# Completion waits on the Pool engine around the neighbourhood-head operand splits in attention

A Trainium2 kernel in raw Bass, reviewed for correctness before it was run.

## The reference

~~~python
import math
import jax, jax.numpy as jnp
from jax import lax
import numpy as np
D_MODEL = 1024
BATCH = 1
SEQ = 512
DEPTH = 2
GRID_W = 64
CTX_LEN = 256
MLA_HEADS = 8
MLA_NOPE = 64
MLA_ROPE = 32
MLA_QK = MLA_NOPE + MLA_ROPE
MLA_V = 64
MLA_Q_RANK = 768
MLA_KV_RANK = 256
MLA_WIDTH = MLA_HEADS * MLA_V
MLA_SCALE = 1.0 / math.sqrt(MLA_QK)
NA_HEADS = 4
NA_HEAD_DIM = 64
NA_WIDTH = NA_HEADS * NA_HEAD_DIM
NA_WIN_R = 8
NA_WIN_C = 16
NA_SCALE = 1.0 / math.sqrt(NA_HEAD_DIM)
POOL_WINDOWS = (2, 4, 8, 16)
POOL_GROUPS = 4
POOL_GROUP_DIM = 64
POOL_WIDTH = POOL_GROUPS * POOL_GROUP_DIM
MIX_WIDTH = MLA_WIDTH + NA_WIDTH + POOL_WIDTH
IN_COLS = MLA_Q_RANK + MLA_KV_RANK + MLA_ROPE + 3 * NA_WIDTH + POOL_WIDTH
D_FF = 2816
N_MOD = 9
ROPE_BASE = 10000.0
Q_BLOCK = 128
EPS = 1e-6
kernel_name = "hybrid_mla_natten_pool_macaron_dit"
def rms_norm(x, gain=None):
    xf = x.astype(jnp.float32)
    y = xf * lax.rsqrt(jnp.mean(xf * xf, axis=-1, keepdims=True) + EPS)
    if gain is not None:
        y = y * gain.astype(jnp.float32)
    return y.astype(x.dtype)
def modulate(h, shift, scale):
    return h * (1.0 + scale) + shift
def swiglu(h, w_gate, w_up, w_down):
    return (jax.nn.silu(h @ w_gate) * (h @ w_up)) @ w_down
def split_cols(z):
    sizes = (MLA_Q_RANK, MLA_KV_RANK, MLA_ROPE, NA_WIDTH, NA_WIDTH, NA_WIDTH, POOL_WIDTH)
    idx, acc = [], 0
    for s in sizes[:-1]:
        acc += s
        idx.append(acc)
    return jnp.split(z, idx, axis=-1)
def axial_rope_tables(n_tok):
    t = jnp.arange(n_tok, dtype=jnp.int32)
    row = (t // GRID_W).astype(jnp.float32)
    col = (t % GRID_W).astype(jnp.float32)
    axis_dim = MLA_ROPE // 2
    inv_freq = ROPE_BASE ** (-jnp.arange(0, axis_dim, 2, dtype=jnp.float32) / axis_dim)
    ar = row[:, None, None] * inv_freq
    ac = col[:, None, None] * inv_freq
    return (jnp.cos(ar), jnp.sin(ar), jnp.cos(ac), jnp.sin(ac))
def rotate(x, cos, sin):
    h = x.shape[-1] // 2
    x1, x2 = x[..., :h], x[..., h:]
    cos = cos.astype(x.dtype)
    sin = sin.astype(x.dtype)
    return jnp.concatenate([x1 * cos - x2 * sin, x1 * sin + x2 * cos], axis=-1)
def axial_rope(x, cos_r, sin_r, cos_c, sin_c):
    a = MLA_ROPE // 2
    return jnp.concatenate([rotate(x[..., :a], cos_r, sin_r), rotate(x[..., a:], cos_c, sin_c)], axis=-1)
def attend(q, k, v, scale):
    s = jnp.einsum('bqhd,bkhd->bhqk', q, k).astype(jnp.float32) * scale
    p = jax.nn.softmax(s, axis=-1).astype(v.dtype)
    return jnp.einsum('bhqk,bkhd->bqhd', p, v)
def blocked_attention(q, k, v, scale):
    B, N, H, Dk = q.shape
    nb = N // Q_BLOCK
    qb = q.reshape(B, nb, Q_BLOCK, H, Dk).transpose(1, 0, 2, 3, 4)
    out = lax.map(lambda qi: attend(qi, k, v, scale), qb)
    return out.transpose(1, 0, 2, 3, 4).reshape(B, N, H, v.shape[-1])
def mla_qkv(cq_in, ckv_in, kr_in, g_cq, w_q_up, g_ckv, w_kv_up, g_q, g_k, rope):
    B, N, _ = cq_in.shape
    q = (rms_norm(cq_in, g_cq) @ w_q_up).reshape(B, N, MLA_HEADS, MLA_QK)
    kv = (rms_norm(ckv_in, g_ckv) @ w_kv_up).reshape(B, N, MLA_HEADS, MLA_NOPE + MLA_V)
    k_nope, v = kv[..., :MLA_NOPE], kv[..., MLA_NOPE:]
    k_rope = jnp.broadcast_to(kr_in[:, :, None, :], (B, N, MLA_HEADS, MLA_ROPE))
    k = jnp.concatenate([k_nope, k_rope], axis=-1)
    q = rms_norm(q, g_q)
    k = rms_norm(k, g_k)
    if rope is not None:
        q = jnp.concatenate([q[..., :MLA_NOPE], axial_rope(q[..., MLA_NOPE:], *rope)], axis=-1)
        k = jnp.concatenate([k[..., :MLA_NOPE], axial_rope(k[..., MLA_NOPE:], *rope)], axis=-1)
    return q, k, v
def na_qkv(q_in, k_in, v_in, g_q, g_k):
    B, N, _ = q_in.shape
    shp = (B, N, NA_HEADS, NA_HEAD_DIM)
    return (rms_norm(q_in.reshape(shp), g_q), rms_norm(k_in.reshape(shp), g_k), v_in.reshape(shp))
def neighborhood_attention(q, k, v, k_ctx, v_ctx, rpb, rows):
    B, S, H, D = q.shape
    kr = min(NA_WIN_R, rows)
    kc = NA_WIN_C
    qg = q.reshape(B, rows, GRID_W, H, D)
    kg = k.reshape(B, rows, GRID_W, H, D)
    vg = v.reshape(B, rows, GRID_W, H, D)
    col = jnp.arange(GRID_W)
    col_start = jnp.clip(col - kc // 2, 0, GRID_W - kc)
    col_idx = col_start[:, None] + jnp.arange(kc)
    col_off = col_idx - col[:, None] + (NA_WIN_C - 1)
    def one_row(r):
        r0 = jnp.clip(r - kr // 2, 0, rows - kr)
        kblk = lax.dynamic_slice_in_dim(kg, r0, kr, axis=1)
        vblk = lax.dynamic_slice_in_dim(vg, r0, kr, axis=1)
        kn = kblk[:, :, col_idx]
        vn = vblk[:, :, col_idx]
        qr = lax.dynamic_index_in_dim(qg, r, axis=1, keepdims=False)
        row_off = r0 + jnp.arange(kr) - r + (NA_WIN_R - 1)
        bias = rpb[:, row_off[None, :, None], col_off[:, None, :]]
        s_loc = jnp.einsum('bwhd,brwkhd->bhwrk', qr, kn).astype(jnp.float32) * NA_SCALE
        s_loc = (s_loc + bias.astype(jnp.float32)).reshape(B, H, GRID_W, kr * kc)
        s_ctx = jnp.einsum('bwhd,bchd->bhwc', qr, k_ctx).astype(jnp.float32) * NA_SCALE
        p = jax.nn.softmax(jnp.concatenate([s_loc, s_ctx], axis=-1), axis=-1).astype(v.dtype)
        p_loc = p[..., :kr * kc].reshape(B, H, GRID_W, kr, kc)
        p_ctx = p[..., kr * kc:]
        return (jnp.einsum('bhwrk,brwkhd->bwhd', p_loc, vn)
                + jnp.einsum('bhwc,bchd->bwhd', p_ctx, v_ctx))
    out = lax.map(one_row, jnp.arange(rows))
    return out.transpose(1, 0, 2, 3, 4).reshape(B, S, H, D)
def multiscale_pool(u, w_pool, pool_scale):
    B, N, _ = u.shape
    uf = u.astype(jnp.float32)
    cs = jnp.concatenate([jnp.zeros((B, 1, POOL_WIDTH), jnp.float32), jnp.cumsum(uf, axis=1)], axis=1)
    t = jnp.arange(N)
    outs = []
    for g, w in enumerate(POOL_WINDOWS):
        lo = jnp.clip(t - w // 2, 0, N)
        hi = jnp.clip(t + w // 2, 0, N)
        seg = cs[:, :, g * POOL_GROUP_DIM:(g + 1) * POOL_GROUP_DIM]
        cnt = (hi - lo).astype(jnp.float32)[None, :, None]
        outs.append((seg[:, hi] - seg[:, lo]) / cnt - uf[..., g * POOL_GROUP_DIM:(g + 1) * POOL_GROUP_DIM])
    pooled = jnp.stack(outs, axis=2).astype(u.dtype)
    y = jnp.einsum('bngc,gcd->bngd', pooled, w_pool)
    return y.reshape(B, N, POOL_WIDTH) * pool_scale
def token_mixing(hx, hc, w_in, g_cq, w_q_up, g_ckv, w_kv_up, g_mla_q, g_mla_k,
                 g_na_q, g_na_k, na_rpb, w_pool, pool_scale, w_out, rope, rows, need_ctx):
    B, S, _ = hx.shape
    C = hc.shape[1]
    zx = split_cols(hx @ w_in)
    zc = split_cols(hc @ w_in)
    qa_x, ka_x, va_x = mla_qkv(zx[0], zx[1], zx[2], g_cq, w_q_up, g_ckv, w_kv_up, g_mla_q, g_mla_k, rope)
    qa_c, ka_c, va_c = mla_qkv(zc[0], zc[1], zc[2], g_cq, w_q_up, g_ckv, w_kv_up, g_mla_q, g_mla_k, None)
    ya_x = blocked_attention(qa_x, jnp.concatenate([ka_c, ka_x], axis=1),
                             jnp.concatenate([va_c, va_x], axis=1), MLA_SCALE).reshape(B, S, MLA_WIDTH)
    qb_x, kb_x, vb_x = na_qkv(zx[3], zx[4], zx[5], g_na_q, g_na_k)
    qb_c, kb_c, vb_c = na_qkv(zc[3], zc[4], zc[5], g_na_q, g_na_k)
    yb_x = neighborhood_attention(qb_x, kb_x, vb_x, kb_c, vb_c, na_rpb, rows).reshape(B, S, NA_WIDTH)
    yc_x = multiscale_pool(zx[6], w_pool, pool_scale)
    out_x = jnp.concatenate([ya_x, yb_x, yc_x], axis=-1) @ w_out
    if not need_ctx:
        return out_x, None
    ya_c = attend(qa_c, ka_c, va_c, MLA_SCALE).reshape(B, C, MLA_WIDTH)
    yb_c = attend(qb_c, kb_c, vb_c, NA_SCALE).reshape(B, C, NA_WIDTH)
    yc_c = multiscale_pool(zc[6], w_pool, pool_scale)
    out_c = jnp.concatenate([ya_c, yb_c, yc_c], axis=-1) @ w_out
    return out_x, out_c
def setup_inputs(seed: int = 0) -> dict:
    key = jax.random.key(seed)
    ks = jax.random.split(key, 24)
    f32 = jnp.float32
    L = DEPTH
    def nrm(k, shape, s):
        return jax.random.normal(k, shape, f32) * s
    return {
        "x": nrm(ks[0], (BATCH, SEQ, D_MODEL), 1.0),
        "c": nrm(ks[1], (BATCH, D_MODEL), 1.0),
        "ctx": nrm(ks[2], (BATCH, CTX_LEN, D_MODEL), 1.0),
        "c_ctx": nrm(ks[3], (D_MODEL,), 1.0),
        "w_mod": nrm(ks[4], (L, D_MODEL, N_MOD * D_MODEL), 0.5 * D_MODEL ** -0.5),
        "b_mod": nrm(ks[5], (L, N_MOD * D_MODEL), 0.02),
        "w_ffn_gate": nrm(ks[6], (L, 2, D_MODEL, D_FF), D_MODEL ** -0.5),
        "w_ffn_up": nrm(ks[7], (L, 2, D_MODEL, D_FF), D_MODEL ** -0.5),
        "w_ffn_down": nrm(ks[8], (L, 2, D_FF, D_MODEL), D_FF ** -0.5),
        "w_in": nrm(ks[9], (L, D_MODEL, IN_COLS), D_MODEL ** -0.5),
        "g_cq": 1.0 + nrm(ks[10], (L, MLA_Q_RANK), 0.05),
        "w_q_up": nrm(ks[11], (L, MLA_Q_RANK, MLA_HEADS * MLA_QK), MLA_Q_RANK ** -0.5),
        "g_ckv": 1.0 + nrm(ks[12], (L, MLA_KV_RANK), 0.05),
        "w_kv_up": nrm(ks[13], (L, MLA_KV_RANK, MLA_HEADS * (MLA_NOPE + MLA_V)), MLA_KV_RANK ** -0.5),
        "g_mla_q": 1.0 + nrm(ks[14], (L, MLA_QK), 0.05),
        "g_mla_k": 1.0 + nrm(ks[15], (L, MLA_QK), 0.05),
        "g_na_q": 1.0 + nrm(ks[16], (L, NA_HEAD_DIM), 0.05),
        "g_na_k": 1.0 + nrm(ks[17], (L, NA_HEAD_DIM), 0.05),
        "na_rpb": nrm(ks[18], (L, NA_HEADS, 2 * NA_WIN_R - 1, 2 * NA_WIN_C - 1), 0.1),
        "w_pool": nrm(ks[19], (L, POOL_GROUPS, POOL_GROUP_DIM, POOL_GROUP_DIM), POOL_GROUP_DIM ** -0.5),
        "pool_scale": 1.0 + nrm(ks[20], (L, POOL_WIDTH), 0.05),
        "w_out": nrm(ks[21], (L, MIX_WIDTH, D_MODEL), MIX_WIDTH ** -0.5),
    }
def reference(x, c, ctx, c_ctx, w_mod, b_mod, w_ffn_gate, w_ffn_up, w_ffn_down, w_in,
              g_cq, w_q_up, g_ckv, w_kv_up, g_mla_q, g_mla_k, g_na_q, g_na_k, na_rpb,
              w_pool, pool_scale, w_out):
    B, S, D = x.shape
    rows = S // GRID_W
    rope = axial_rope_tables(S)
    xc = ctx
    for l in range(DEPTH):
        last = l == DEPTH - 1
        mx = (jax.nn.silu(c) @ w_mod[l] + b_mod[l]).reshape(B, N_MOD, 1, D)
        mc = (jax.nn.silu(c_ctx) @ w_mod[l] + b_mod[l]).reshape(1, N_MOD, 1, D)
        x = x + 0.5 * mx[:, 2] * swiglu(modulate(rms_norm(x), mx[:, 0], mx[:, 1]),
                                        w_ffn_gate[l, 0], w_ffn_up[l, 0], w_ffn_down[l, 0])
        xc = xc + 0.5 * mc[:, 2] * swiglu(modulate(rms_norm(xc), mc[:, 0], mc[:, 1]),
                                          w_ffn_gate[l, 0], w_ffn_up[l, 0], w_ffn_down[l, 0])
        yx, yc = token_mixing(modulate(rms_norm(x), mx[:, 3], mx[:, 4]),
                              modulate(rms_norm(xc), mc[:, 3], mc[:, 4]),
                              w_in[l], g_cq[l], w_q_up[l], g_ckv[l], w_kv_up[l], g_mla_q[l], g_mla_k[l],
                              g_na_q[l], g_na_k[l], na_rpb[l], w_pool[l], pool_scale[l], w_out[l],
                              rope, rows, not last)
        x = x + mx[:, 5] * yx
        x = x + 0.5 * mx[:, 8] * swiglu(modulate(rms_norm(x), mx[:, 6], mx[:, 7]),
                                        w_ffn_gate[l, 1], w_ffn_up[l, 1], w_ffn_down[l, 1])
        if not last:
            xc = xc + mc[:, 5] * yc
            xc = xc + 0.5 * mc[:, 8] * swiglu(modulate(rms_norm(xc), mc[:, 6], mc[:, 7]),
                                              w_ffn_gate[l, 1], w_ffn_up[l, 1], w_ffn_down[l, 1])
    return x
_drawn_inputs = setup_inputs
def setup_inputs(seed=0):
    import zlib
    import numpy as np
    out = dict(_drawn_inputs(seed))
    spreads = {}
    factors = {'ctx': 3.042,
     'g_cq': 8.0,
     'g_ckv': 8.0,
     'g_mla_q': 8.0,
     'g_mla_k': 8.0,
     'g_na_q': 8.0,
     'g_na_k': 8.0,
     'na_rpb': 25.055,
     'pool_scale': 5.949}
    for name, (base, spread) in spreads.items():
        noise = np.random.default_rng([zlib.crc32(name.encode()), seed]).standard_normal(out[name].shape)
        drawn = base * np.exp(spread * noise) if base else spread * noise
        out[name] = __import__('jax').numpy.asarray(drawn.astype(out[name].dtype))
    for name, factor in factors.items():
        out[name] = (out[name] * factor).astype(out[name].dtype)
    return out
~~~

## The kernel before

This version failed with a data race:

~~~text
RaceCondition: Serialization hazard (Pool instruction with Q7 core 0 writing SBUF partitions 64-79 then Pool instruction with Q7 core 4 writing SBUF partitions 64-79): the earlier instruction is Pool instruction #131 and engine Pool is only synchronized with Pool instructions through #129 when the current instruction issues; two Q7 cores both reading, or both writing, the same 16 SBUF partitions at the same time can corrupt data and hang the Pool engine (seen on trn2 hardware). Make the Pool engine wait for the earlier instruction's completion before it issues the current one.
Earlier instruction:
I-1434 :  PL TensorTensor wait:S[a_hi]>=18 out=[dt.float32r@qs_lo0_154_set+49152:[[768, 64], [1, 768]]] in=[dt.float32@na_f_135_set:[[3072, 64], [1, 768]], dt.float32@qs_hi0_153_set:[[768, 64], [1, 768]]] op=AluOpType.subtract 
Current instruction:
I-1437 :  PL TensorTensor wait:S[a_hi]>=19 out=[dt.float32r@vn_both0_139_set+64:[[1536, 128], [128, 12], [1, 64]]] in=[dt.float32@vn_f_136_set:[[1536, 128], [256, 6], [1, 128]], dt.float32@vn_both0_139_set:[[1536, 128], [128, 12], [1, 64]]] op=AluOpType.subtract  update:S[a_lo]++1
~~~

Parts that the change does not touch are left out, as marked.

~~~python
from contextlib import ExitStack
import numpy as np
import concourse.bass as bass
from concourse import mybir
F32 = mybir.dt.float32
F32R = mybir.dt.float32r
ALU = mybir.AluOpType
ACT = mybir.ActivationFunctionType
AX_X = mybir.AxisListType.X
P = 128
D_MODEL = 1024
KD = D_MODEL // P
SEQ, CTX = 512, 256
TOK = SEQ + CTX
PARTS = ((0, SEQ), (SEQ, TOK))
DEPTH = 2
GRID_W = 64
MLA_HEADS, NOPE, ROPE, V_DIM = 8, 64, 32, 64
QK = NOPE + ROPE
Q_RANK, KV_RANK = 768, 256
MLA_SCALE = QK ** -0.5
NA_HEADS, NA_DIM, WIN_R, WIN_C = 4, 64, 8, 16
NA_WIDTH = NA_HEADS * NA_DIM
NA_SCALE = NA_DIM ** -0.5
POOL_G = 4
D_FF = 2816
N_MOD = 9
MOD_TILES = N_MOD * KD
EPS = 1e-6
NEG = -1.0e30
C_Q, C_KV, C_KR = 0, Q_RANK, Q_RANK + KV_RANK
C_QN = C_KR + ROPE
C_KN, C_VN, C_POOL = C_QN + NA_WIDTH, C_QN + 2 * NA_WIDTH, C_QN + 3 * NA_WIDTH
ROWS = SEQ // GRID_W
COLS = P // ROWS
COL_GROUPS = GRID_W // COLS
NEAR = [(0, 2), (0, 3), (1, 4), (2, 4)]
BIAS_FIRST = [0, 2 * P, 2 * P, 5 * P]
BIAS_COLS = 7 * P
STATS = 6
V_BMOD, V_GCQ, V_GCKV, V_PSC, V_GQ, V_GK, V_GNQ, V_GNK = 0, 72, 78, 80, 82, 83, 84, 85
PAD = 8
POOLW = PAD + CTX + PAD + SEQ + PAD
MIX_ORDER = [("pool", 0), ("cq", 0), ("cq", 1), ("cq", 2), ("wpool", 0), ("pool", 1), ("cq", 3), ("cq", 4), ("cq", 5),
             ("wpool", 1), ("ckv", 0), ("ckv", 1)]
MIX_COL = {"pool": C_POOL, "cq": C_Q, "ckv": C_KV}
# ... lines 47 to 51 left out
MIX_FEATURES = _n
# ... lines 53 to 59 left out
UNITS = [units_of(l) for l in range(DEPTH)]
KQ, KKV = Q_RANK // P, KV_RANK // P
HALF_Q = MLA_HEADS // 2 * QK
KV_COLS = MLA_HEADS * (NOPE + V_DIM)
VN_PITCH = NA_WIDTH + ROPE
WREG = 2 * 2304
PIECES = [("qn", KD, 2560, NA_WIDTH, c * P, P) for c in range(2)] + [("kn", KD, 0, NA_WIDTH, c * P, P) for c in range(2)] + \
# ... lines 67 to 69 left out
MIX_TILES = [x for x in MIX_ORDER if x[0] != "wpool"]
T_P = len(MIX_TILES)
T_WO = T_P + len(PIECES)
PIECE_OF = {"qn": (0, 2, 2560, NA_WIDTH, NA_WIDTH, KD), "kn": (2, 4, 0, NA_WIDTH, NA_WIDTH, KD),
            "vn": (4, 7, 2304, VN_PITCH, VN_PITCH, KD), "q0": (7, 9, 0, HALF_Q, HALF_Q, KQ),
            "q1": (9, 11, 2304, HALF_Q, HALF_Q, KQ), "kv": (11, 13, 0, KV_COLS, KV_COLS, KKV)}
SPLIT_AT = {("qn", 0, 0): 2, ("qn", 0, 1): 3, ("kn", 0, 0): 4, ("kn", 0, 1): 5, ("kn", 0, 2): 6, ("vn", 0, 0): 7,
            ("vn", 0, 1): 8, ("q", 0, 0): 9, ("q", 0, 1): 10, ("q", 1, 0): 11, ("q", 1, 1): 12}
REGION_AFTER = {2: ("ckv", 1), 4: "qn", 7: "kn", 9: "vn", 11: "q0"}
FF_PLAN = [[(4, 0), (0, 3), (0, 3), (0, 3)]] * 4
WIDTHS = []
FF_T0, FF_O0, MIX_T0, MIX_O0, FF_STAGES = [], [], [], [], []
N_START = SEQ // P + CTX // P + 2
# ... lines 83 to 102 left out
N_TILES, O_END = len(WIDTHS), _o
F_TILES = D_FF // P
PITCH = KQ * HALF_Q // 2
SLOT_AT = [0, PITCH * 4, 2 * PITCH * 4, 3 * PITCH * 4, (2 * PITCH + WREG) * 4, (3 * PITCH + WREG) * 4, 44544]
RAW_AT = [18432, 36352]
ORDER = [1, 3, 5, 6, 2, 0, 4]
LOW_NO = [0, 1, 3, 2, 4, 5, 6]
SUM_NO = {1: 1, 2: 2, 4: 3, 5: 4}
# ... lines 111 to 148 left out
START_MOD = 2 * KD
MOD_GROUP = 4
PAIR_PLACES = [(p, up, h) for p in range(3) for up in range(2) for h in range(2) if (p, up, h) != (2, 1, 1)] + [(2, 1, 2), (2, 1, 3)]
# ... lines 152 to 161 left out
DOT_PLAN = _dot_plan()
DOT_ORDER = [("up", 0, i, h) for i in range(4) for h in range(2)]
# ... lines 164 to 166 left out
def program(nc, x, c, ctx_in, c_ctx, w_mod, w_mod_rows, b_mod, w_gate, w_up, w_down, w_in, g_cq, w_q_up, g_ckv, w_kv_up,
            g_mla_q, g_mla_k, g_na_q, g_na_k, na_rpb, w_pool, pool_scale, w_out,
            k_ident, k_cos, k_sin, k_invcnt, out):
    with ExitStack() as ctx:
        def sem(name):
            return ctx.enter_context(nc.semaphore(name))
# ... lines 173 to 228 left out
        na_st = sb("na_st", [P, 3, NA_WIDTH], F32, "scratch", TOK * 4)
        sqk = sb("sqk", [P, 2, MLA_HEADS * NOPE], F32, "scratch", 0)
        q_f = sb("q_f", [P, MLA_HEADS, TOK], F32, "harea", 0)
        x_grid = xT[:, :, 0:SEQ].rearrange("p k (g r c) -> p k r g c", g=COL_GROUPS, r=ROWS)
        k_f = sb("k_f", [P, MLA_HEADS, TOK], F32, "harea", KD * TOK * 4)
        q_st = sb("q_st", [P, 3, HALF_Q], F32, "harea", KD * TOK * 4)
        turned = sb("turned", [P, 2, MLA_HEADS // 2 * ROPE], F32, "harea", (KD * TOK + 3 * HALF_Q) * 4)
        k_st = sb("k_st", [P, 3, MLA_HEADS * QK], F32, "wring", hi_at + 2304 * 4)
        RQ, RK = Q_RANK // P, KV_RANK // P
        cq_hi = sb("cq_hi", [P, RQ, TOK], F32R, "sarea", 0)
# ... lines 239 to 244 left out
        vn_f = sb("vn_f", [P, TOK // P, NA_WIDTH], F32, "sarea", na_at + 4 * TOK * 4)
        v_both = sb("v_both", [P, TOK // P, MLA_HEADS, 2 * V_DIM], F32R, "sarea", 0)
        y_f = sb("y_f", [P, 6, TOK], F32, "harea", KD * TOK * 4)
        vn_both = [sb(f"vn_both{i}", [P, TOK // P, 2, 2 * NA_DIM], F32R, at, off * TOK * 4)
# ... lines 249 to 258 left out
        prob = sb("prob", [P, 3, TOK], F32, "wring", 8 * TOK * 4)
        att_set = [[sb(n, [P, TOK], F32R, at, off * TOK * 4) for n, at, off in places]
                   for places in ((("qs_hi0", "sarea", 8), ("qs_lo0", "sarea", 9), ("ks_hi0", "sarea", 10),
                                   ("ks_lo0", "sarea", 11)),
# ... lines 263 to 279 left out
        kr_tmp = sb("kr_tmp", [P, SEQ // P, ROPE], F32)
        u_stat = sb("u_stat", [P, 2, 4, MLA_HEADS], F32)
        c_stat = sb("c_stat", [P, 7, 8], F32)
        stat = sb("stat", [P, STATS, 3], F32)
        nstat = sb("nstat", [P, 2, TOK // P], F32)
        ident = sb("ident", [P, P], F32)
        ones = sb("ones", [P, P], F32)
        eps = sb("eps", [P, 1], F32)
        mod_first = sb("mod_first", [P, KD, START_MOD * P], F32, "sarea", 0)
        mod_rows = sb("mod_rows", [P, MOD_GROUP * P], F32, "harea", KD * TOK * 4)
        crows = sb("crows", [P, P], F32, "scratch", 3 * TOK * 4)
        vrows = sb("vrows", [P, DEPTH, P], F32, "sarea", START_MOD * KD * P * 4)
        vecs = sb("vecs", [P, DEPTH, P], F32)
        vecs_half = sb("vecs_half", [P, DEPTH, P], F32)
        cs = sb("cs", [P, KD, 2], F32)
        mod = sb("mod", [P, DEPTH * MOD_TILES, 2], F32)
        mv = sb("mv", [P, 3, KD, 2], F32)
        pair = [ctx.enter_context(nc.psum_tensor(f"pair{i}", [P, 1024], F32)) for i in range(2)]
        pmid = ctx.enter_context(nc.psum_tensor("pmid", [P, 1024], F32))
        psum2 = ctx.enter_context(nc.psum_tensor("psum2", [P, 1024], F32))
        x_loaded, const_loaded = [sem(f"x_loaded{i}") for i in range(TOK // P)], sem("const_loaded")
        c_loaded, c_turned = sem("c_loaded"), sem("c_turned")
        vec_zero, vec_loaded = sem("vec_zero"), sem("vec_loaded")
        gain_scaled = sem("gain_scaled")
        const_set, cs_ready, vec_half_ready = sem("const_set"), sem("cs_ready"), sem("vec_half_ready")
        w_loaded = [sem("w_loaded0"), sem("w_loaded1")]
        w_hi_done, w_lo_done = sem("w_hi_done"), sem("w_lo_done")
        acc_done = sem("acc_done")
        acc_free = [sem("acc_free0"), sem("acc_free1")]
        mod_loaded, mod_step = [sem("mod_loaded0"), sem("mod_loaded1")], sem("mod_step")
        cs_spread, cs_rows_done = sem("cs_spread"), sem("cs_rows_done")
        mod_first_loaded = [sem(f"mod_first_loaded{k}") for k in range(KD)]
        mod_zeroed, mod_done, mod_row_copied = sem("mod_zeroed"), sem("mod_done"), sem("mod_row_copied")
        mod_turned, mod_started = sem("mod_turned"), sem("mod_started")
        mv_ready = sem("mv_ready")
        gate_ready = sem("gate_ready")
        n_sq, n_acc, n_sum, n_std, n_rstd = (sem(f"n_{k}") for k in ("sq", "acc", "sum", "std", "rstd"))
        n_t, n_hi, n_lo = (sem(f"n_{k}") for k in ("t", "hi", "lo"))
        n_spread, n_whole, n_lo_pool = (sem(f"n_{k}") for k in ("spread", "whole", "lo_pool"))
        n_unit, rows_squared = sem("n_unit"), sem("rows_squared")
        tail_done, tail_read = sem("tail_done"), sem("tail_read")
        s_hi_done = sem("s_hi_done")
        table_loaded, turn_ready = sem("table_loaded"), sem("turn_ready")
        inv_loaded = sem("inv_loaded")
        wp_zeroed, wp_done, wp_read = (sem(f"wp_{k}") for k in ("zeroed", "done", "read"))
        wp_hi_done, wp_lo_done = sem("wp_hi_done"), sem("wp_lo_done")
        pads_set, pool_step, pool_hi_done, pool_lo_done = (
            sem(n) for n in ("pads_set", "pool_step", "pool_hi_done", "pool_lo_done"))
        c_sq, c_added, c_hi, c_sum, c_read, c_root = (sem(f"c_{k}") for k in ("sq", "added", "hi", "sum", "read", "root"))
        u_sq, u_sum, u_std, u_rec, u_t = (sem(f"u_{k}") for k in ("sq", "sum", "std", "rec", "t"))
        k_summed, k_refined, v_done, v_free = sem("k_summed"), sem("k_refined"), sem("v_done"), sem("v_free")
        kr_out, kr_sq, kr_sum, kr_turn = (sem(f"kr_{k}") for k in ("out", "sq", "sum", "turn"))
        q_part, q_turned, k_roped = sem("q_part"), sem("q_turned"), sem("k_roped")
        ev_dve, ev_act = sem("ev_dve"), sem("ev_act")
        w_loaded_pool = sem("w_loaded_pool")
        a_hi, a_lo, v_hi_done = sem("a_hi"), sem("a_lo"), sem("v_hi_done")
        a_s, a_max, a_exp, a_rsum, a_copied, a_t, a_pth, a_ptl, a_pv, a_out = (
            sem(f"a_{k}") for k in ("s", "max", "exp", "rsum", "copied", "t", "pth", "ptl", "pv", "out"))
        a_added, na_stacked = sem("a_added"), sem("na_stacked")
        bias_hi_done, bias_lo_done, ident_ready = sem("bias_hi_done"), sem("bias_lo_done"), sem("ident_ready")
        tt_loaded = [sem("tt_loaded0"), sem("tt_loaded1")]
        y_hi_done, y_lo_done, y_last_done = sem("y_hi_done"), sem("y_lo_done"), sem("y_last_done")
        s_lo_done = sem("s_lo_done")
        raw_loaded = [sem("raw_loaded0"), sem("raw_loaded1")]
        g_prod, g_hi, g_lo, g_sum, g_copied, g_comb, g_silu, g_mul = (
            sem(f"g_{k}") for k in ("prod", "hi", "lo", "sum", "copied", "comb", "silu", "mul"))
        t_summed, t_hi_done, t_lo_done = (sem(f"t_{k}") for k in ("summed", "hi_done", "lo_done"))
        out_turned, out_copied, out_stored = (sem(f"out_{k}") for k in ("turned", "copied", "stored"))
        def load(eng, t, src, dst):
            if not (t.stride == 0 and t.const < 2):
                eng.wait_ge(w_lo_done, t.n(-1))
            eng.dma_start(dst, src).then_inc(w_loaded[t.odd], 16)
        def split_hi(eng, t, w, done, raw=w_raw):
            if w == 0:
                return
            if done is not None:
                eng.wait_ge(acc_done, done.n(1))
            eng.wait_ge(w_loaded[t.odd], t.half(1, 16))
            eng.activation(w_hi[:, t.odd, 0:w], raw[:, t.odd, 0:w], ACT.Copy).then_inc(w_hi_done, 1)
        def split_lo(eng, t, w, raw=w_raw):
            if w == 0:
                return
            eng.wait_ge(w_hi_done, t.n(1))
            eng.tensor_tensor(w_lo[:, t.odd, 0:w], raw[:, t.odd, 0:w], w_hi[:, t.odd, 0:w].bitcast(F32),
                              ALU.subtract).then_inc(w_lo_done, 1)
        def read_out(o):
            return o.half(1)
        def product(eng, t, o, chunks, lhs, rhs, cols, at=lambda a: a):
            products(eng, [(t, o, lhs)], chunks, rhs, cols, None, at)
        def products(eng, outs, chunks, rhs, cols, before_chunk=None, at=lambda a: a, late=0):
            for t, o, lhs in outs:
                if t is not None:
                    eng.wait_ge(w_hi_done, t.n(1))
                eng.wait_ge(acc_free[o.odd], o.half())
                for turn in (range(chunks - late), range(chunks - late, chunks)):
                    for k in turn:
                        if before_chunk:
                            before_chunk(k)
                        wh = lhs(k)[0]
                        for a, b in cols:
                            (rh, rl), dst = rhs(k, a, b), pair[o.odd][0:wh.shape[-1], at(a):at(a) + b - a]
                            eng.matmul(dst, wh, rl, start=k == 0, stop=False)
                            eng.matmul(dst, wh, rh, start=False, stop=False)
                    if t is not None and 0 in turn:
                        eng.wait_ge(w_lo_done, t.n(1))
                    for k in turn:
                        wl = lhs(k)[1]
                        for a, b in cols:
                            rh, dst = rhs(k, a, b)[0], pair[o.odd][0:wl.shape[-1], at(a):at(a) + b - a]
                            last = eng.matmul(dst, wl, rh, start=False, stop=k == chunks - 1)
                last.then_inc(acc_done, 1)
        def wtile(t, per=P):
            return lambda k: (w_hi[:, t.odd, k * per:(k + 1) * per], w_lo[:, t.odd, k * per:(k + 1) * per])
        def h_moving(k, a, b):
# ... lines 394 to 420 left out
        def pool_chunks(n):
            return sum(1 for i in range(n) if on_pool(i))
        def wait_low(eng, n):
            if n - pool_chunks(n):
# ... lines 425 to 465 left out
        SUM_AT = TOK
# ... lines 467 to 567 left out
        def part_products(eng, o, chunks, lhs, rhs, a, b, before=None, done=None):
            for k in range(chunks):
                if before:
                    before(k)
                part_product(eng, o, k, lhs, rhs, a, b, k == 0, k == chunks - 1, done)
        def part_product(eng, o, k, lhs, rhs, a, b, first, end, done):
            (wh, wl), (rh, rl), dst = lhs(k), rhs(k, a, b), pair[o.odd][:, a:b]
            eng.matmul(dst, wh, rh, start=first, stop=False)
            eng.matmul(dst, wh, rl, start=False, stop=False)
            last = eng.matmul(dst, wl, rh, start=False, stop=end)
# ... lines 578 to 724 left out
        X_NORM = {}
# ... lines 726 to 753 left out
        MOD_STRIPE = P // (START_MOD // MOD_GROUP)
# ... lines 755 to 766 left out
        def dots_before(inst):
            return sum(sum(DOT_PLAN[n].values()) for n in range(inst))
        def dots_at(inst, place):
            first = dots_before(inst)
            for at in DOT_ORDER:
                if at == place:
                    break
                first += DOT_PLAN[inst].get(at, 0)
            return range(first, first + DOT_PLAN[inst].get(place, 0))
        def mod_load(eng, m):
            n = m - START_MOD
# ... lines 778 to 810 left out
        NEXT_BLOCK = {0: (0, 1), 1: (1, 0), 2: (1, 1)}
        def ff_cols(inst):
            return PARTS[:1] if inst == 3 else PARTS
        EVEN = ((0, TOK // 2), (TOK // 2, TOK))
# ... lines 815 to 869 left out
        def pair_product(eng, inst, s, p, up, j):
# ... lines 871 to 885 left out
            if j == 6:
                eng.wait_ge(g_comb, 3 * g + 2)
            (mh, ml), dst, first = moving(inst, j), product_bank(inst, up, j), j in (0, 1, 3)
            for k in range(KD // 2):
                wh, wl = p_hi[n][:, k * P:(k + 1) * P], p_lo[n][:, k * P:(k + 1) * P]
                eng.matmul(dst, wh, ml[:, k, :], start=first and k == 0, stop=False, skip_group_check=True)
                eng.matmul(dst, wh, mh[:, k, :], start=False, stop=False, skip_group_check=True)
                last = eng.matmul(dst, wl, mh[:, k, :], start=False, stop=k == KD // 2 - 1, skip_group_check=True)
# ... lines 894 to 974 left out
        def ff_sp(eng, inst, following):
            if inst % 2:
                eng.wait_ge(y_lo_done, (KD - 1) * (inst // 2 + 1))
            for s, st in enumerate(FF_STAGES[inst]):
                last_stage = s == len(FF_STAGES[inst]) - 1
# ... lines 980 to 1064 left out
        PLACE_OF = {0: (0, 0), 1: (1, 1), 2: (0, 1), 3: (0, 0), 4: (1, 1), 5: (0, 1)}
# ... lines 1066 to 1376 left out
        def tile_at(n):
            return sum(1 for kind, _ in MIX_ORDER[0:n] if kind != "wpool")
        def mix_outs(l, n):
            kind, c = MIX_ORDER[n]
# ... lines 1381 to 1389 left out
        TURNS = {"qn": 1, "kn": 1, "vn": 0, "q": 1, "k": 2}
        NORMED, TURN_AT, EV_DVE, EV_ACT, Q_UNITS, TURN_EV = [[], []], [[], []], [0], [0], [0], [[], []]
        nu = ti = 0
        for l in range(DEPTH):
# ... lines 1394 to 1407 left out
            EV_ACT.append(act_n)
            Q_UNITS.append(Q_UNITS[-1] + sum(1 for unit in UNITS[l] if unit[0] == "q"))
        BANKS = [pmid[:, 0:512], pmid[:, 512:1024], psum2[:, 0:512], psum2[:, 512:1024]]
        C_READS = 5
# ... lines 1412 to 1424 left out
        VALUES_AT = {-2: (0,), -1: (1, 2), 0: (3,), 1: (4, 5)}
# ... lines 1426 to 1444 left out
        def unit_product(eng, l, u):
# ... lines 1446 to 1450 left out
            if kind == "k":
                latent_product(eng, t, pair[o.odd][:, 0:MLA_HEADS * NOPE], 0, NOPE).then_inc(acc_done, 1)
                return
            hi, lo = (cq_hi, cq_lo) if kind == "q" else (h_hi, h_lo)
# ... lines 1455 to 1463 left out
        def unit_turn(eng, l, u):
# ... lines 1465 to 1471 left out
            elif kind == "q":
                i = u - first_unit(l, "q")
                eng.wait_ge(q_turned, Q_UNITS[l] + i + 1)
                blocks = [q_st[:, i % 3, h * QK:(h + 1) * QK] for h in range(MLA_HEADS // 2)]
            else:
                eng.wait_ge(acc_free[o.odd], read_out(o))
                eng.wait_ge(k_roped, TOK // P * l + t + 1)
                blocks = [k_st[:, t % 3, h * QK:(h + 1) * QK] for h in range(MLA_HEADS)]
            for b in range(TURNS[kind]):
                j = TURN_AT[l][u] - TURN_AT[l][0] + b
# ... lines 1482 to 1541 left out
        LAST_Y = 5
        def first_out_product(eng, l, t, o, cols):
            eng.wait_ge(w_lo_done, t.n(1))
            eng.wait_ge(acc_free[o.odd], o.half())
            eng.wait_ge(y_lo_done, (KD - 1) * (l + 1))
            lhs = wo_tile(0)
            for k in [k for k in range(KD) if k != LAST_Y]:
# ... lines 1549 to 1603 left out
        def mix_sp(eng, l):
# ... lines 1605 to 1618 left out
            for j in range(2):
                eng.dma_start(na_tt[:, j, :], na_rpb[l, j]).then_inc(tt_loaded[j], 16)
            stack_na(eng, l, MLA_HEADS, w)
            for j in range(2):
                stack_na(eng, l, MLA_HEADS + 1 + j, w)
                eng.wait_ge(a_s, ATT_C0[l] + 4 * nb + (nb // 2) * j + SEQ // P)
                eng.dma_start(na_tt[:, j, :], na_rpb[l, 2 + j]).then_inc(tt_loaded[j], 16)
            stack_na(eng, l, MLA_HEADS + 3, w)
            eng.wait_ge(a_pv, (ATT_C0[l] + 4 * nb) // 2)
            for j in range(2):
# ... lines 1629 to 1659 left out
        def unit_heads(kind, o):
            if kind == "k":
                return pair[o.odd][:, 0:MLA_HEADS * NOPE].rearrange("p (h d) -> p h d", d=NOPE)
            d = QK if kind == "q" else NA_DIM
            return pair[o.odd][:, 0:4 * d].rearrange("p (h d) -> p h d", d=d)
# ... lines 1665 to 1912 left out
        PARTS_TURNED = [0, 5 + 3 * 2 * (SEQ // P)]
# ... lines 1914 to 1946 left out
        def turn_queries(eng, l):
            heads, part, first = MLA_HEADS // 2, PARTS_TURNED[l] + 5, first_unit(l, "q")
            for u, (kind, g, t) in enumerate(UNITS[l]):
                if kind != "q":
                    continue
                i, o = u - first, uo(l, u)
                src = q_st[:, i % 3, :].rearrange("p (h d) -> p h d", d=QK)[:, :, NOPE:]
                eng.wait_ge(acc_free[o.odd], read_out(o))
# ... lines 1955 to 1970 left out
        def stage_ropes(eng, l):
            for u, (kind, g, t) in enumerate(UNITS[l]):
# ... lines 1973 to 1978 left out
                eng.tensor_tensor(k_st[:, t % 3, :].rearrange("p (h d) -> p h d", d=QK)[:, :, NOPE:],
                                  kr_n[:, t, :].unsqueeze(1).broadcast_to([P, MLA_HEADS, ROPE]),
                                  u_stat[:, NORMED[l][u] % 2, 2, :].unsqueeze(2).broadcast_to([P, MLA_HEADS, ROPE]),
                                  ALU.mult).then_inc(k_roped, 1)
        def mix_pool(eng, l):
# ... lines 1984 to 2026 left out
        ATT_SPLITS = 26
# ... lines 2028 to 2033 left out
        def near(kind, q0):
            if q0 >= SEQ:
                return 0, 0
            first, end = NEAR[q0 // P] if kind == "na" else (0, SEQ // P)
            return first, end - first
        def moved(kind, q0, a):
            first, n = near(kind, q0)
            return first * P - (SEQ - n * P) if a < SEQ else 0
        def n_chunks(l):
            return 6 * att_chunks(l)
        def att_group(l, c):
            kind, i, j, q0, _ = chunk_info(l, c)
            return (2 * i + j if kind == "mla" else MLA_HEADS + 2 * i + j), q0 == 0
        def group_first(l, g):
            per = att_chunks(l) // 2
            return g * per
        GROUPS = MLA_HEADS + NA_HEADS
        def na_rows(g):
            j = (g - MLA_HEADS) % 2
            return slice(j * NA_DIM, (j + 1) * NA_DIM), slice((1 - j) * NA_DIM, (2 - j) * NA_DIM)
        def splits(g, w=TOK):
            qh, ql, kh, kl = att_set[g % 2]
            if g < MLA_HEADS:
                return 2 * g, [(q_f[0:QK, g, 0:w], qh[0:QK, 0:w], ql[0:QK, 0:w]), (k_f[0:QK, g, :], kh[0:QK, :], kl[0:QK, :])]
            i, j = divmod(g - MLA_HEADS, 2)
            r, o = na_rows(g)
            out = [(na_f[r, i + 2, :], kh[r, :], kh[o, :]), (na_f[r, i, 0:w], qh[r, 0:w], ql[r, 0:w])]
            if j == 0:
                values = vn_f[:, :, i * P:(i + 1) * P].rearrange("p k (j d) -> p k j d", j=2)
                out.append((values, vn_both[i][:, :, :, 0:NA_DIM], vn_both[i][:, :, :, NA_DIM:]))
            return 2 * g + (g > MLA_HEADS) + (g > MLA_HEADS + 2), out
        def stack_na(eng, l, g, w):
            qh = att_set[g % 2][0]
            r, o = na_rows(g)
            eng.wait_ge(a_hi, ATT_SPLITS * l + splits(g)[0] + 2)
            eng.dma_start(qh[o, 0:w].bitcast(F32), qh[r, 0:w].bitcast(F32)).then_inc(na_stacked, 16)
        def biased(l, c):
            kind, _, _, q0, _ = chunk_info(l, c)
# ... lines 2072 to 2079 left out
        def latent_parts(l, c):
            return sum(1 for layer in range(l + 1) for x in range(c if layer == l else n_chunks(layer))
                       if chunk_info(layer, x)[3] < SEQ)
        def turn_no(l, c):
# ... lines 2084 to 2087 left out
        Y_ORDER = [0, 1, 6, 7, 2, 3, 4, 5]
        def y_split_at(l, s):
            (pair_n, at), per = divmod(s, att_chunks(l)), att_chunks(l) // 2
            return {(1, 7): [0], (2, 7): [1], (3, per + 1): [6], (3, per + 2): [7], (3, per + 3): [2],
# ... lines 2092 to 2102 left out
        def attention_pe(eng, l):
# ... lines 2104 to 2109 left out
            for s in range(n + 4):
                if s == 2:
                    eng.wait_ge(v_free, TOK // P * (l + 1))
                if s < n:
                    kind, i, j, q0, keys = chunk_info(l, s)
                    g, new = att_group(l, s)
                    qh, ql, kh, kl = att_set[g % 2]
                    rows = slice(0, QK) if kind == "mla" else slice(0, 2 * NA_DIM)
                    if new:
                        eng.wait_ge(a_lo, ATT_SPLITS * l + splits(g)[0] + len(splits(g)[1]))
                        if kind == "na":
                            eng.wait_ge(na_stacked, 16 * (NA_HEADS * l + g - MLA_HEADS + 1))
                    wait_if(eng, a_exp, c0 + s - 1)
                    for a, b in keys:
# ... lines 2124 to 2129 left out
                    if biased(l, s):
                        first, a = BIAS_FIRST[q0 // P], keys[0][0]
                        eng.wait_ge(bias_lo_done, bias_tables(l, s))
                        for table in (na_hi, na_lo):
                            last = eng.matmul(pair[s % 2][:, a:SEQ], ident_r[:, :], table[:, j, first:first + SEQ - a],
                                              start=False, stop=table is na_lo)
                    last.then_inc(a_s, 1)
# ... lines 2137 to 2146 left out
                if s >= 4:
# ... lines 2148 to 2162 left out
                    for k in kc[:len(kc) // 2] if part == 0 else kc[len(kc) // 2:]:
                        c1, c2 = [h for h in range(2) if k in tiles[h]][0], [h for h in range(2) if k in tiles[h]][-1] + 1
                        dst, slots = both[:, c1:c2, :], slice(2 * (b % 2) + c1, 2 * (b % 2) + c2)
                        ph, pl = pt_hi[:, k, slots, :], pt_lo[:, k, slots, :]
                        first, end = k == kc[0], k == kc[-1]
                        if first:
                            eng.matmul(dst, vals[:, k, :], ph, start=True, stop=False)
                        last = eng.matmul(dst[0:V_DIM], vals[:, k, 0:V_DIM], pl, start=False, stop=False)
                        if not first:
                            last = eng.matmul(dst, vals[:, k, :], ph, start=False, stop=end)
                    if part:
# ... lines 2174 to 2176 left out
                eng.activation(hi, src, ACT.Copy).then_inc(a_hi, 1)
        def attention_act(eng, l):
            c0, n = ATT_C0[l], n_chunks(l)
            eng.wait_ge(ev_dve, EV_DVE[l + 1])
            for s in range(n + 5):
                for k in y_split_at(l, s):
                    if k < 6:
                        eng.wait_ge(a_out, y_done(l, k))
                    y_hi(eng, l, k)
                if 2 <= s < n + 2:
                    c = s - 2
                    if c >= 4:
                        eng.wait_ge(a_pv, c0 // 2 + (c - 4) // 2 + 1)
                    kind, _, _, q0, keys = chunk_info(l, c)
                    for number, (a, b) in enumerate(keys, turn_no(l, c)):
                        d = moved(kind, q0, a)
                        eng.wait_ge(a_t, number + 1)
                        eng.activation(pt_hi[:, (a + d) // P:(b + d) // P, c % 4, :], turned_at(number, a, b),
                                       ACT.Copy).then_inc(a_pth, 1)
                if s >= 5 and s % 2 and s < n + 4:
                    b = (s - 5) // 2
                    kind, i, j, q0, _ = chunk_info(l, 2 * b)
                    r, other, bank = slice(j * 64, j * 64 + 64), slice(64 - j * 64, 128 - j * 64), (b % 2) * 512
                    eng.wait_ge(a_pv, c0 // 2 + b + 1)
                    eng.activation(y_f[r, i if kind == "mla" else 4 + i, q0:q0 + 2 * P], psum2[other, bank:bank + 2 * P],
                                   ACT.Copy).then_inc(a_copied, 1)
                if s < n:
                    kind, i, j, q0, keys = chunk_info(l, s)
                    a, b = keys[0][0], TOK
                    eng.wait_ge(a_max, c0 + s + 1)
                    if s >= 3:
                        eng.wait_ge(a_t, turn_no(l, s - 2))
                    eng.activation(prob[:, s % 3, a:b], pair[s % 2][:, a:b], ACT.Exp, bias=stat[:, s % STATS, 0:1], accum_out=stat[:, s % STATS, 1:2]).then_inc(a_exp, 1)
                if bias_at(l, s):
                    i, j = bias_at(l, s)
                    eng.wait_ge(tt_loaded[j], 16 * (2 * l + i + 1))
                    eng.activation(na_hi[:, j, :], na_tt[:, j, :], ACT.Copy).then_inc(bias_hi_done, 1)
                if n <= s < n + 2:
                    t = Nth(0, 1, MIX_T0[l] + T_WO + s - n)
                    eng.wait_ge(w_loaded[t.odd], t.half(1, 16))
                    eng.activation(wo_hi[:, s - n, :], wo_first[:, t.odd, :], ACT.Copy).then_inc(w_hi_done, 1)
                for delay in range(3):
                    g, new = att_group(l, s - delay) if 0 <= s - delay < n else (0, False)
                    if new and g + 1 < GROUPS:
                        if delay == 0:
                            eng.wait_ge(a_s, c0 + s)
                        attention_split_hi(eng, l, g + 1, slice(delay, delay + 1))
        def attention_pool(eng, l):
            n, w = n_chunks(l), y_cols(l)[-1][1]
            def split(g):
                first, operands = splits(g, w)
                for m, (src, hi, lo) in enumerate(operands):
                    if g == 0 and m == 1:
                        continue
                    eng.wait_ge(a_hi, ATT_SPLITS * l + first + m + 1)
                    if g >= MLA_HEADS and m == 1:
                        eng.tensor_tensor(att_set[g % 2][1][na_rows(g)[1], 0:w], src, hi.bitcast(F32), ALU.subtract)
                    eng.tensor_tensor(lo, src, hi.bitcast(F32), ALU.subtract).then_inc(a_lo, 1)
            split(0)
            for s in range(n):
                g, new = att_group(l, s)
                if new and g + 1 < GROUPS:
                    split(g + 1)
                if bias_at(l, s):
                    i, j = bias_at(l, s)
                    eng.wait_ge(bias_hi_done, 4 * l + 2 * i + j + 1)
                    eng.tensor_tensor(na_lo[:, j, :], na_tt[:, j, :], na_hi[:, j, :].bitcast(F32), ALU.subtract)\
                       .then_inc(bias_lo_done, 1)
                for k in y_split_at(l, s):
                    eng.wait_ge(y_hi_done, KD * l + Y_ORDER.index(k) + 1)
                    eng.tensor_tensor(h_lo[:, k, 0:w], y_src(k, w), h_hi[:, k, 0:w].bitcast(F32), ALU.subtract)\
                       .then_inc(y_lo_done, 1)
        def attention_dve(eng, l):
            c0, n = ATT_C0[l], n_chunks(l)
            src, hi, lo = splits(0)[1][1]
            eng.wait_ge(a_hi, ATT_SPLITS * l + 2)
            eng.tensor_tensor(lo, src, hi.bitcast(F32), ALU.subtract).then_inc(a_lo, 1)
            for t in VALUES_AT[1]:
                value_lo(eng, l, t)
            for s in range(n + 6):
                if s < n:
                    a, b = chunk_info(l, s)[4][0][0], TOK
                    eng.wait_ge(a_s, c0 + s + 1)
                    eng.tensor_reduce(stat[:, s % STATS, 0:1], pair[s % 2][:, a:b], AX_X, ALU.max, negate=True).then_inc(a_max, 1)
                if s >= 6:
                    b = (s - 6) // 2
                    kind, i, j, q0, _ = chunk_info(l, 2 * b)
                    r, bank = slice(j * 64, j * 64 + 64), (b % 2) * 512
                    y = y_f[r, i if kind == "mla" else 4 + i, q0:q0 + 2 * P]
                if s >= 6 and s % 2:
                    eng.wait_ge(a_added, c0 // 2 + b + 1)
                    eng.tensor_tensor(y, y, psum2[r, bank + 2 * P:bank + 4 * P], ALU.mult).then_inc(a_out, 1)
                elif s >= 6:
                    eng.wait_ge(a_copied, c0 // 2 + b + 1)
                    eng.tensor_tensor(y, y, psum2[r, bank:bank + 2 * P], ALU.add).then_inc(a_added, 1)
                if 2 <= s < n + 2:
                    c = s - 2
                    kind, _, _, q0, keys = chunk_info(l, c)
                    for number, (a, b) in enumerate(keys, turn_no(l, c)):
                        d = moved(kind, q0, a)
                        eng.wait_ge(a_pth, number + 1)
                        eng.tensor_tensor(pt_lo[:, (a + d) // P:(b + d) // P, c % 4, :], turned_at(number, a, b),
                                          pt_hi[:, (a + d) // P:(b + d) // P, c % 4, :].bitcast(F32), ALU.subtract)\
                           .then_inc(a_ptl, 1)
                if n + 1 <= s < n + 3:
                    t = Nth(0, 1, MIX_T0[l] + T_WO + s - n - 1)
                    eng.wait_ge(w_hi_done, t.n(1))
                    eng.tensor_tensor(wo_lo[:, s - n - 1, :], wo_first[:, t.odd, :], wo_hi[:, s - n - 1, :].bitcast(F32),
                                      ALU.subtract).then_inc(w_lo_done, 1)
                if 1 <= s <= n and s % 2 == 0:
                    c = s - 1
                    eng.wait_ge(a_exp, c0 + c + 1)
                    if c >= STATS:
                        eng.wait_ge(a_pv, c0 // 2 + (c - STATS) // 2 + 1)
# ... lines 2291 to 2323 left out
        N_VEC = DEPTH * 10
# ... lines 2325 to 2447 left out
_INS = ["x", "c", "ctx", "c_ctx", "w_mod", "w_mod_rows", "b_mod", "w_ffn_gate", "w_ffn_up", "w_ffn_down", "w_in", "g_cq", "w_q_up",
# ... lines 2449 to 2469 left out
def near_table(rpb):
    row, col = np.arange(ROWS), np.arange(COLS)
    table = np.full((DEPTH, NA_HEADS, ROWS, COLS, BIAS_COLS // P, ROWS, COLS), NEG, np.float32)
    for group in (0, 1, 3):
        first, end = NEAR[group]
        for c in range(COLS):
            q = group * COLS + c
            start = min(max(q - WIN_C // 2, 0), GRID_W - WIN_C)
            for k in range(start, start + WIN_C):
                tile = BIAS_FIRST[group] // P + k // COLS - first
                for r in range(ROWS):
                    table[:, :, r, c, tile, :, k % COLS] = rpb[:, :, row - r + WIN_R - 1, k - q + WIN_C - 1]
    return table.reshape(DEPTH, NA_HEADS, P, BIAS_COLS)
def kernel(**inputs):
    import concourse.bacc as bacc
# ... lines 2485 to 2489 left out
    for name, value in [(n, laid_out[n]) for n in _INS] + list(constants().items()):
        a = np.ascontiguousarray(value)
        arrays[f"in_{name}"] = a
        args.append(nc.dram_tensor(f"in_{name}", a.shape, mybir.dt.from_np(a.dtype), kind="ExternalInput").ap())
    args.append(nc.dram_tensor("out", (1, SEQ, D_MODEL), F32, kind="ExternalOutput").ap())
# ... lines 2495 to 2497 left out
~~~

## The change

The neighbourhood heads write some low parts onto the other 64 partitions, so a Q7 core writes partitions that belong to another core. The change makes Pool wait for each such instruction before it issues the next. A new semaphore `na_low_twice` covers the duplicated query low part, and a wait on `a_lo` follows every neighbourhood split. Before the first split of each neighbourhood head, Pool also waits on `y_lo_done` for the output splits it has already issued in this layer and earlier ones.

~~~diff
--- before.py
+++ after.py
@@ -334,9 +334,9 @@
         w_loaded_pool = sem("w_loaded_pool")
         a_hi, a_lo, v_hi_done = sem("a_hi"), sem("a_lo"), sem("v_hi_done")
         a_s, a_max, a_exp, a_rsum, a_copied, a_t, a_pth, a_ptl, a_pv, a_out = (
             sem(f"a_{k}") for k in ("s", "max", "exp", "rsum", "copied", "t", "pth", "ptl", "pv", "out"))
-        a_added, na_stacked = sem("a_added"), sem("na_stacked")
+        a_added, na_stacked, na_low_twice = sem("a_added"), sem("na_stacked"), sem("na_low_twice")
         bias_hi_done, bias_lo_done, ident_ready = sem("bias_hi_done"), sem("bias_lo_done"), sem("ident_ready")
         tt_loaded = [sem("tt_loaded0"), sem("tt_loaded1")]
         y_hi_done, y_lo_done, y_last_done = sem("y_hi_done"), sem("y_lo_done"), sem("y_last_done")
         s_lo_done = sem("s_lo_done")
@@ -2228,11 +2228,18 @@
                 for m, (src, hi, lo) in enumerate(operands):
                     if g == 0 and m == 1:
                         continue
                     eng.wait_ge(a_hi, ATT_SPLITS * l + first + m + 1)
+                    if g >= MLA_HEADS and m == 0:
+                        eng.wait_ge(y_lo_done, sum(k in sum((y_split_at(l, x) for x in range(group_first(l, g - 1))), [])
+                                                   for k in range(KD)) + KD * l)
                     if g >= MLA_HEADS and m == 1:
-                        eng.tensor_tensor(att_set[g % 2][1][na_rows(g)[1], 0:w], src, hi.bitcast(F32), ALU.subtract)
+                        eng.tensor_tensor(att_set[g % 2][1][na_rows(g)[1], 0:w], src, hi.bitcast(F32), ALU.subtract)\
+                           .then_inc(na_low_twice, 1)
+                        eng.wait_ge(na_low_twice, NA_HEADS * l + g - MLA_HEADS + 1)
                     eng.tensor_tensor(lo, src, hi.bitcast(F32), ALU.subtract).then_inc(a_lo, 1)
+                    if g >= MLA_HEADS:
+                        eng.wait_ge(a_lo, ATT_SPLITS * l + first + m + 1)
             split(0)
             for s in range(n):
                 g, new = att_group(l, s)
                 if new and g + 1 < GROUPS:
~~~

## The check

The check is the build for the chip, then a run in the instruction-level simulator with its race detector on. The run must end, and the outputs must be finite and agree with the reference within bounds. The ways it can end:

A. it passes
B. a data race: two accesses to the same memory (SBUF, PSUM or DRAM) that nothing orders, a PSUM bank conflict among them
C. a semaphore race: a wait that different increments can meet, or an increment or clear that is not ordered with a wait and can change what the wait sees
D. deadlock or hang: instructions wait on each other for ever, whether the build finds the cycle, the simulator stops, or the run times out
E. NaN or inf turns up in an output or on the way
F. wrong values: finite, but they differ from the reference by more than the check allows
G. a read of memory that was never written or still holds another tile's data, or an access out of bounds
H. the build refuses the kernel: no space, an operand or instruction that the hardware rules do not allow, or a check of the builder such as low-precision accumulation
I. the chip stops the program with an error

## The review, before the run

**The reported hazard.** For g >= 8 the key split writes `kh[o, :]` from rows `r`, and the duplicated query split writes `att_set[g % 2][1][na_rows(g)[1], 0:w]` from rows `r`. In both, cores 0-3 write partitions 64-127 when `j == 0`. The dup now increments `na_low_twice` and is waited for. Every other split with g >= 8 is followed by a wait on `a_lo`. The reported pair, dup then `vn_both`, is therefore ordered, and so is the key split before it.

**`na_low_twice`.** There is one increment per neighbourhood group, 4 per layer, and the wait is `NA_HEADS * l + g - MLA_HEADS + 1`. Safe.

**`a_lo`.** Starts for g = 8..11 are 16, 19, 21, 24 and the total is 26, which equals `ATT_SPLITS`. The DVE increment for g = 0, m = 1 is part of the count. Each wait needs every increment issued so far, including Pool's own latest one. No later increment can stand in for it, because Pool is the only engine left to produce them in that layer. Safe.

**First cross-core write after MLA work.** The wait on `a_hi` for g = 8, m = 0 follows ACT's exp of group 7's first chunk. That needs `a_max`, then `a_s`, then PE's `a_lo` wait for group 7. Group 7's splits are therefore complete.

**Bias tables.** Pool also issues `na_lo` subtractions, and the change adds no Pool wait on `bias_lo_done`. A later cross-core split is ordered if PE has already consumed that table. `bias_at` is not shown. The second-pair tables load after four chunks of group 8 or 9, so a step in the next group looks likely, and PE's wait would then order it. This is a residual race risk in layer 0.

**`y_lo_done`: the least trusted place.** The new wait is the number of y chunks in `y_split_at(l, x)` for `x < group_first(l, g - 1)`, plus `KD * l`. Pool calls `split(g)` at step `group_first(l, g - 1)`, before that step's own y splits. The first term is therefore exactly what Pool has issued in this layer so far. The second term must equal what earlier layers contributed.

The existing consumers say how much that is. `first_out_product` waits `y_lo_done` for `(KD - 1) * (l + 1)` and then takes every k except `LAST_Y = 5`. `ff_sp` waits for `(KD - 1) * (inst // 2 + 1)`. Chunk 5 has its own semaphore, `y_last_done`. It finishes only after the last head pair, beyond Pool's `range(n)`. So `y_lo_done` rises by 7 per layer. The 8-per-layer rule belongs to `y_hi_done`, whose wait is `KD * l + Y_ORDER.index(k) + 1`.

Layer 0: `KD * l` is 0. With 6 chunks per group, g = 8 waits for chunks 0 and 1 (value 2), and g = 9 also counts 6, 7 and 2 (value 5). Pool has issued those increments, so the waits pass.

Layer 1: with 4 chunks per group, g = 8 is split at step 28. Chunks 0 and 1 were split at steps 15 and 23. The semaphore can reach 7 + 2 = 9, but the wait asks for 8 + 2 = 10. The only visible increment of `y_lo_done` is Pool's own, in this same loop after the wait. Pool stops at g = 8, m = 0, so `a_lo` never covers group 8. PE then waits on it, and ACT and DVE stop behind PE. Any hidden y entries add equally to both sides, so the shortfall of one remains.

**Numerics and shapes.** No operand, dtype or address changes. `sum(..., [])` needs lists from `y_split_at`, and the visible entries are lists.

Chances: A 5%, B 10%, C 2%, D 79%, E 0%, F 1%, G 1%, H 2%, I 0%.

Forecast: D.

## The result

The version deadlocked.

~~~text
DeadlockException: Deadlock detected!
simulate(): machine quiescent with 12 timeline(s) still parked — deadlock:
  core 0 I-1005: parked on SemWait { wait: SyncWait { sync_type: semaphore, id: 195, ant_name: Some("a_hi"), wait_mode: sem_ge_imm, wait_value: Some(47), wait_reg: None }, receive_overhead_ns: 0 }
  core 0 I-1704: parked on SemWait { wait: SyncWait { sync_type: semaphore, id: 217, ant_name: Some("y_lo_done"), wait_mode: sem_ge_imm, wait_value: Some(10), wait_reg: None }, receive_overhead_ns: 35 }
  core 0 I-1706: parked on DeviceAcquire { device: Engine { engine: Pool, component: WAIT_STAGE }, role: OTHER, parts: DeviceParts { mask: 65535, mode: 0 } }
  core 0 I-17431: parked on SemWait { wait: SyncWait { sync_type: semaphore, id: 196, ant_name: Some("a_lo"), wait_mode: sem_ge_imm, wait_value: Some(45), wait_reg: None }, receive_overhead_ns: 12 }
  core 0 I-25028: parked on SemWait { wait: SyncWait { sync_type: semaphore, id: 203, ant_name: Some("a_t"), wait_mode: sem_ge_imm, wait_value: Some(181), wait_reg: None }, receive_overhead_ns: 8 }
  core 0 I-25030: parked on DeviceAcquire { device: Engine { engine: Activation, component: WAIT_STAGE }, role: OTHER, parts: DeviceParts { mask: 65535, mode: 0 } }
  core 0 I-25032: parked on DeviceAcquire { device: Engine { engine: Activation, component: WAIT_STAGE }, role: OTHER, parts: DeviceParts { mask: 65535, mode: 0 } }
  core 0 I-32075: parked on SemWait { wait: SyncWait { sync_type: semaphore, id: 198, ant_name: Some("a_s"), wait_mode: sem_ge_imm, wait_value: Some(105), wait_reg: None }, receive_overhead_ns: 7 }
  core 0 I-32077: parked on DeviceAcquire { device: Engine { engine: DVE, component: WAIT_STAGE }, role: OTHER, parts: DeviceParts { mask: 65535, mode: 0 } }
  core 0 I-32079: parked on DeviceAcquire { device: Engine { engine: DVE, component: WAIT_STAGE }, role: OTHER, parts: DeviceParts { mask: 65535, mode: 0 } }
  core 0 I-32081: parked on DeviceAcquire { device: Engine { engine: DVE, component: WAIT_STAGE }, role: OTHER, parts: DeviceParts { mask: 65535, mode: 0 } }
  core 0 I-32083: parked on DeviceAcquire { device: Engine { engine: DVE, component: WAIT_STAGE }, role: OTHER, parts: DeviceParts { mask: 65535, mode: 0 } }
  Core 0: PL waits for an instruction of its own.
  The program has branches, so an instruction said to be still to come may never run.
[cut]
~~~

## The repair

A later version passed the same check. Against the failing version:

~~~diff
--- before.py
+++ after.py
@@ -2225,19 +2225,19 @@
             n, w = n_chunks(l), y_cols(l)[-1][1]
             def split(g):
                 first, operands = splits(g, w)
                 for m, (src, hi, lo) in enumerate(operands):
                     if g == 0 and m == 1:
                         continue
                     eng.wait_ge(a_hi, ATT_SPLITS * l + first + m + 1)
                     if g >= MLA_HEADS and m == 0:
                         eng.wait_ge(y_lo_done, sum(k in sum((y_split_at(l, x) for x in range(group_first(l, g - 1))), [])
-                                                   for k in range(KD)) + KD * l)
+                                                   for k in range(KD)) + (KD - 1) * l)
                     if g >= MLA_HEADS and m == 1:
                         eng.tensor_tensor(att_set[g % 2][1][na_rows(g)[1], 0:w], src, hi.bitcast(F32), ALU.subtract)\
                            .then_inc(na_low_twice, 1)
                         eng.wait_ge(na_low_twice, NA_HEADS * l + g - MLA_HEADS + 1)
                     eng.tensor_tensor(lo, src, hi.bitcast(F32), ALU.subtract).then_inc(a_lo, 1)
                     if g >= MLA_HEADS:
                         eng.wait_ge(a_lo, ATT_SPLITS * l + first + m + 1)
             split(0)
             for s in range(n):
~~~

## Why

**The fault.** Pool's wait on `y_lo_done` in `split(g)` counts earlier layers at eight increments each: its target ends in `+ KD * l`, and `KD` is 8. The semaphore rises by only seven per layer. Its other users point to this: `first_out_product` waits for `(KD - 1) * (l + 1)`, and `ff_sp` for `(KD - 1) * (inst // 2 + 1)`. The output product also sets aside `LAST_Y = 5`, and a separate `y_last_done` exists.

In layer 0 the term is zero, so the error does not show.

**Arithmetic in layer 1.** A group has 4 chunks and a head pair 8. `split(8)` is called at s = `group_first(l, 7)` = 28. Before that step `y_split_at` gives chunk 0 at s = 15 (1 * 8 + 7) and chunk 1 at s = 23 (2 * 8 + 7). The target is therefore 2 + 8 = 10, the `wait_value` the tool prints for `y_lo_done`. Pool has issued 7 + 2 = 9 increments. The tool does not print the semaphore's value. The repaired target for this same wait is 9 and is met, while 10 is not, which agrees with 9.

**Code order.** The waiter is inside `split(g + 1)` at s = 28. The next visible increment is Pool's own y split of chunk 6 at s = 29 (3 * 8 + 5), later in the same loop of `attention_pool`. Pool waits for an instruction that stands behind the wait. The tool says the same: "PL waits for an instruction of its own."

**The other parked engines.**
- PE waits for `a_lo` >= 45 = 26 + 16 + 3, all three splits of group 8 in layer 1. Pool stopped before the first of them.
- DVE waits for `a_s` >= 105. With `c0` = 72, that is s = 32, the first chunk of group 8, whose scores PE issues only after its `a_lo` wait.
- SP waits for `a_hi` >= 47 = 26 + 19 + 2, from `stack_na` for group 9. ACT starts group 9's high splits only at the end of its step 32.
- ACT waits for `a_t` >= 181, a turned probability from PE. The chunk it belongs to depends on `turn_no`, which is not printed in full.

The entries on `WAIT_STAGE` are instructions queued behind a parked one on Pool, Activation and DVE.

**The repair.** One term changes: `KD * l` becomes `(KD - 1) * l`. The target in layer 1 for group 8 becomes 9, exactly what Pool has issued, so it can be reached and still covers every y split issued before it. This is a cure. The wait remains and still holds back the cross-partition split until those splits complete.

The new `na_low_twice` semaphore, its increment and wait, and the `a_lo` wait after each neighbourhood split play no part in the deadlock. They are identical in the version that passed, where the race detector no longer reports that pair.

**Not settled.** No run shows whether the `y_lo_done` wait is needed at all. Dropping it was not run. The full table in `y_split_at` is not printed. Further entries before step 28 would raise target and count alike, but the printed target of 10 leaves room for two only.

## On a chip

The fault would stop a chip too: Pool's semaphore wait asks for a count that only its own later instructions can supply, and PE, ACT, DVE and SP stop behind it. The Trainium skill page "Debugging Trainium Hangs" names unsatisfiable semaphore waits as a usual cause of a hang, which ends in an execute timeout. The rest is the code's arithmetic, and no chip run is shown.

## The review in hindsight

The review was right on the letter, the place and the number. The deciding step was to compare the new target with the semaphore's existing consumers: "So `y_lo_done` rises by 7 per layer. The 8-per-layer rule belongs to `y_hi_done`". From that it worked out "9, but the wait asks for 8 + 2 = 10", and the tool printed 10.

It then checked who else could raise the semaphore before letting the shortfall count as a deadlock, and found only Pool itself, after the wait. That is the point the tool states as Pool waiting for its own instruction.

It placed the failure in layer 1 and showed that layer 0 passes because the term is zero. It also noted that unseen entries of `y_split_at` cancel, so the missing lines did not weaken the count.

Its remaining race suspicion, the bias tables on Pool, was not borne out by the later version's check. That version has no extra wait there and passed with the race detector on.

## What to carry to other kernels

When a wait on an existing semaphore is added, derive its per-layer total from its increments and check it against the other waits on that semaphore, which show only a count that is reached, not from a similar one nearby: here the high half counted 8 per layer and the low half 7. Evaluate the target on the second trip of the outer loop, because a term multiplied by the loop index is zero on the first. When an engine waits on a semaphore that it alone raises, the target must not exceed what it has issued before the wait, or it waits for itself.
